# A change to a kernel

A Trainium2 kernel in raw Bass. Each change is traced through the code before it is run; then its result is given, and at the end why.

## The inputs

From the reference program:

~~~python
D_MODEL = 1024
BATCH = 1
SEQ = 512
DEPTH = 1
N_MEM = 256
D_MIX = D_MODEL
D_A = D_MIX // 4
D_B = D_MIX // 4
D_C = D_MIX // 2
H_A = 4
H_B = 4
H_C = 4
DH_A = D_A // H_A
DH_B = D_B // H_B
DH_C = D_C // H_C
CHUNK = 128
CONV_B = 31
CONV_C = 4
CONV_F = 3
N_XHEADS = 4
DH_X = D_MODEL // N_XHEADS
D_FF = ((8 * D_MODEL // 3 + 255) // 256) * 256
D_IN = 2 * D_A + 2 * D_B + 2 * D_C + 2 * H_C
RMS_EPS = 1e-6
LN_EPS = 1e-5
DEPTH_2 = 2
NSA_HEADS = 8
NSA_KV_GROUPS = 2
NSA_HPG = NSA_HEADS // NSA_KV_GROUPS
NSA_HEAD_DIM = 64
NSA_WIDTH = NSA_HEADS * NSA_HEAD_DIM
NSA_KV_WIDTH = NSA_KV_GROUPS * NSA_HEAD_DIM
NSA_N_KV = 6
CMP_BLOCK = 32
CMP_STRIDE = 16
SEL_BLOCK = 64
SEL_TOP_N = 16
WINDOW = 512
NSA_QBLOCK = 64
POOL_WINDOWS = (2, 4, 8, 16)
POOL_GROUPS = len(POOL_WINDOWS)
POOL_WIDTH = D_MODEL - NSA_WIDTH
POOL_GROUP_DIM = POOL_WIDTH // POOL_GROUPS
A_IN = NSA_WIDTH + NSA_N_KV * NSA_KV_WIDTH + 3 * NSA_HEADS + POOL_WIDTH
GLA_HEADS = 4
GLA_KEY_WIDTH = D_MODEL // 2
def setup_inputs(seed=0):
    out = dict(first_inputs(seed))
    for name, value in second_inputs(seed + 1).items():
        if name != "x":
            out[name + "_2"] = value
    return out
def setup_inputs(seed=0):
    import zlib
    import numpy as np
    out = dict(_drawn_inputs(seed))
    spreads = {}
    factors = {'b_igate': 64.0,
     'ln_a_g': 8.0,
     'ln_a_b': 8.0,
     'conv_b_b': 4.263,
     'gn_b_g': 8.0,
     'gn_b_b': 8.0,
     'conv_c_b': 3.972,
     'hn_c_g': 7.498,
     'skip_c': 8.0,
     'norm_x_g': 8.0,
     'norm_mem_g': 8.0,
     'norm_ffn_g': 4.052,
     'conv_f_b': 5.231,
     'a_cmp_pos_2': 7.066,
     'a_cmp_b1_2': 39.956,
     'c_gate_b_2': 5.258}
    for name, (base, spread) in spreads.items():
        noise = np.random.default_rng([zlib.crc32(name.encode()), seed]).standard_normal(out[name].shape)
        drawn = base * np.exp(spread * noise) if base else spread * noise
        out[name] = __import__('jax').numpy.asarray(drawn.astype(out[name].dtype))
    for name, factor in factors.items():
        out[name] = (out[name] * factor).astype(out[name].dtype)
    return out
~~~

## The kernel

This version passes the check below. Parts that the changes do not touch are left out, as marked.

~~~python
from contextlib import ExitStack
import numpy as np
import concourse.bass as bass
from concourse import mybir
F32 = mybir.dt.float32
F32R = mybir.dt.float32r
BF16 = mybir.dt.bfloat16
ACT = mybir.ActivationFunctionType
ALU = mybir.AluOpType
AX = mybir.AxisListType
P = 128
D = 1024
S = 512
MEM = 256
KC = D // P
# ... lines 16 to 18 left out
HID = 4096
GROUPS = HID // P // KC
CONV_B, CONV_C, CONV_F = 31, 4, 3
RING = 4
TILE = KC * P
RMS_EPS, LN_EPS = 1e-6, 1e-5
ALPHA = 4.0 ** 0.25
# ... lines 26 to 29 left out
STAGES = [("mix_in", 17), ("mem_kv", 16), ("mix_out", 8), ("xq", 8), ("xo", 8),
          ("glu0", 24), ("glu1", 24), ("glu2", 20),
          ("nsa_in", 15), ("nsa_out", 8), ("mlp_a", 64), ("gla_in", 25), ("gla_out", 8), ("mlp_b", 64)]
START, END = {}, {}
_at = 0
for _name, _n in STAGES:
    START[_name], END[_name] = _at, _at + _n
    _at += _n
# ... lines 38 to 43 stand in the diff
PARAMS = [("norm_mix_g", 8), ("norm_x_g", 8), ("norm_mem_g", 8), ("norm_ffn_g", 8), ("final_g", 8),
          ("ln1_g", 16), ("ln1_b", 16), ("ln2_g", 16), ("ln2_b", 16),
          ("conv_b_w", 2 * CONV_B), ("conv_b_b", 2), ("gn_b_g", 2), ("gn_b_b", 2),
          ("conv_c_w", 4 * CONV_C), ("conv_c_b", 4), ("hn_c_g", 4), ("skip_c", 4),
          ("conv_f_w", FC * CONV_F), ("conv_f_b", FC), ("pool_scale", 4), ("cmp_b1", 2), ("cmp_pos", 64),
          ("gate_b", 4), ("gla_g", 2), ("b_igate", 1), ("b_fgate", 1)]
CONSTS = [("ident", P), ("tri01", P), ("causal_neg", P), ("avg64", P), ("avg128", P), ("ones", P),
# ... lines 51 to 59 left out
def columns(table):
    at, out = 0, {}
# ... lines 62 to 76 left out
    def add(w, cols, k0=0, kc=KC):
        tiles.append(tile_of(w, k0, kc, cols))
# ... lines 79 to 142 left out
    for name, (at, n) in where.items():
# ... lines 144 to 205 left out
def memory_map(nc):
    m = {}
    at = 16512
    def place(name, shape, dtype, offset):
        m[name] = nc.alloc_sbuf_tensor_at(name, [P] + shape, dtype, offset=offset, align_bytes=4)[:]
    def region(nbytes):
        nonlocal at
        start = at
        at += nbytes
        return start
# ... lines 216 to 224 left out
    place("h", [KC, S], F32, region(4 * KC * S))
    x = region(8 * KC * S)
    place("x_hi", [KC, S], F32R, x)
    place("x_lo", [KC, S], F32R, x + 4 * KC * S)
    y = region(8 * KC * S)
    place("y_hi", [KC, S], F32R, y)
    place("y_lo", [KC, S], F32R, y + 4 * KC * S)
# ... lines 232 to 237 stand in the diff
    arena = fill(at, [("sq", [2, S]), ("xt", [2, S]), ("rstd", [S]), ("mean", [S])])
    end = nc.sbuf_usable_end
    a = fill(arena, [("mem_k", [KC, MEM]), ("mem_v", [2, D])])
    place("mem_in", [KC, MEM], F32, arena)
    fill(a, [("sum_sq", [S]), ("sum_h", [S])])
# ... lines 243 to 279 left out
class Program:
    def __init__(self, nc, ctx, dram):
        self.nc, self.ctx, self.dram = nc, ctx, dram
        self.m = memory_map(nc)
        self.acc = ctx.enter_context(nc.psum_tensor("acc", [P, RING, 512], F32))[:]
        self.misc = ctx.enter_context(nc.psum_tensor("misc", [P, 4, 512], F32))[:]
# ... lines 286 to 291 stand in the diff
        return self.sems[name]
    def view(self, name):
        for tensor, where in self.tables:
            if name in where:
                at, n = where[name]
                return tensor[:, at:at + n]
        raise KeyError(name)
    def col(self, name, c, rows=P):
        return self.view(name)[0:rows, c:c + 1]
class Own:
    def __init__(self, engine, sem, base=0):
        self.engine, self.sem, self.base, self.n = engine, sem, base, 0
    def mark(self, instruction):
        instruction.then_inc(self.sem, 1)
        self.n += 1
        return self.n
    def settle(self, n=None):
        self.engine.wait_ge(self.sem, self.base + (self.n if n is None else n))
    def link(self, instruction):
        self.mark(instruction)
        self.settle()
def blk(b, n=P):
    return slice(b * n, (b + 1) * n)
def bf(ap):
    return ap.bitcast(F32)
def tensor_program(pr, pe):
    nc, m, acc, misc, sem = pr.nc, pr.m, pr.acc, pr.misc, pr.sem
    mm, turn = nc.tensor.matmul, nc.tensor.transpose
    ident, ones = pr.view("ident"), pr.view("ones")
    x_hi, x_lo, y_hi, y_lo = m["x_hi"], m["x_lo"], m["y_hi"], m["y_lo"]
    def claim(t):
        pe.wait_ge(sem("weights_split"), t + 1)
        if not isinstance(t, int) or t >= RING:
            pe.wait_ge(sem("tile_out"), t - RING + 1)
    def dense(t, slot, hi, lo, kc=KC, n=S, ready=None, first=1, after=None):
        claim(t)
        out = acc[:, slot, 0:n]
        for k in range(kc):
            if ready:
                pe.wait_ge(sem(ready), first + k)
            mm(out, m["w_hi"][:, slot, k], hi[:, k, 0:n], start=k == 0, stop=False)
            mm(out, m["w_hi"][:, slot, k], lo[:, k, 0:n], start=False, stop=False)
            last = mm(out, m["w_lo"][:, slot, k], hi[:, k, 0:n], start=False, stop=k == kc - 1)
            if k == kc - 1:
                last.then_inc(sem("tile_done"), 1)
# ... lines 337 to 356 stand in the diff
        per = TILE // width
        tiles = KC // per
        for j in range(tiles):
            pe.wait_ge(sem("weights_split"), t0 + j + 1)
            w_hi, w_lo = (m[w][:, (t0 + j) % RING].rearrange("p k n -> p (k n)") for w in ("w_hi", "w_lo"))
            for b in range(blocks):
                per_bank = 512 // width
                first, final = b % per_bank == 0, b % per_bank == per_bank - 1
                if j == 0 and first:
                    pe.wait_ge(sem("tile_out"), t0 + b // per_bank - RING + 1)
                out = acc[:, (t0 + b // per_bank) % RING, blk(b % per_bank, width)]
                for i in range(per):
# ... lines 369 to 371 left out
                    last = mm(out, lo[:, k, blk(b)], w_hi[:, blk(i, width)], start=False,
                              stop=k == KC - 1 and final)
            last.then_inc(sem("tile_done"), 1)
    def stage(name, hi, lo, n, at=0, width=S, norm=None, ready=None):
        if norm:
            opening(START[name], START[name], norm)
        for i in range(3 if norm else 0, n):
            t = START[name] + at + i
# ... lines 380 to 391 stand in the diff
    opening(0, 0, "mix")
    pe.wait_ge(sem("norm_rstd"), 1)
    sum_squares("mem", MEM)
    stage("mix_in", x_hi, x_lo, 10, at=3)
    tokens(13, 256, x_hi, x_lo, TB)
    stage("mix_in", x_hi, x_lo, 2, at=15)
    pe.wait_ge(sem("norm_ready"), chunks_before("mem") + KC)
# ... lines 399 to 415 left out
        last = turn(misc[:, 3, blk(sb, 4)], m["z"][0:4, 0, blk(sb)], ident[0:4, 0:4])
# ... lines 417 to 420 left out
    def std_mean(i, src, avg, ready, count):
        pe.wait_ge(sem(ready), count)
        if i >= 2:
            pe.wait_ge(sem("std_centred"), i - 1)
        mm(misc[:, i % 2, :], pr.view(avg), src, start=True, stop=True).then_inc(sem("std_mean"), 1)
# ... lines 426 to 438 left out
    for head in range(4):
# ... lines 440 to 445 left out
        mm(misc[:, 0, :], wqkv[:, 0, head], xconv, start=True, stop=True).then_inc(sem("qkv"), 1)
        mm(misc[:, 1, :], wqkv[:, 1, head], xconv, start=True, stop=True).then_inc(sem("qkv"), 1)
        for tb in range(TB):
            at = CONV_C - 1 + tb * P
# ... lines 450 to 452 left out
        mm(misc[:, 3, :], row_sel[0:4, head], m["row_M"][0:4], start=True, stop=True).then_inc(sem("M_spread"), 1)
# ... lines 454 to 480 left out
    def x_scores(head):
        for tb in range(TB):
            i = 4 * head + tb
            if i == 0:
                pe.wait_ge(sem("tile_out"), END["xq"])
# ... lines 486 to 513 left out
    def glu_group(g, t0, n):
# ... lines 515 to 517 left out
        for c in range(KC):
            j = 2 * n + c
            dense(t0 + j, (START["glu0"] + j) % RING, y_hi, y_lo, kc=n,
                  ready="glu_hidden" if c == 0 else None, first=8 * g + 1)
# ... lines 522 to 526 left out
    t0 = START["nsa_in"]
    tokens(t0 + 5, 256, x_hi, x_lo, TB)
    def nsa_tile(j, after=None):
# ... lines 530 to 544 left out
        last = turn(misc[:, 2, tb * 32:tb * 32 + 24], m["gate_f"][0:24, blk(tb)], ident[0:24, 0:24])
# ... lines 546 to 576 left out
    pe.wait_ge(sem("tile_out"), END["nsa_in"])
# ... lines 578 to 596 left out
        bank = (0, 3, 1, 2)[tb]
# ... lines 598 to 640 left out
    pool_w = pr.view("pool_w").rearrange("p (g n) -> p g n", g=4)
    pe.wait_ge(sem("pool_r"), 4)
    pe.wait_ge(sem("n_exp"), 2 * len(BATCHES))
    for g in range(4):
        mm(acc[:, g, :], pool_w[:, g], m["u_n"][:, g, 16:], start=True, stop=True).then_inc(sem("pool_o"), 1)
# ... lines 646 to 654 stand in the diff
            dense(START[name] + c, (START[name] + c) % RING, y_hi, y_lo)
        sum_features(norm, 1)
        sum_squares(norm)
    def mlp_group(name, g, norm, hidden, next_norm=None):
        t0 = g * 16 + START[name]
        opening(t0, START[name], norm)
# ... lines 661 to 679 left out
    pe.wait_ge(sem("tile_out"), START["gla_in"] + 1)
    for head in range(4):
        mm(misc[:, head, :], gate_w2[0:16, head], m["a_g"][0:16], start=True, stop=True).then_inc(sem("gla_z"), 1)
    for part in range(4):
# ... lines 684 to 705 left out
        bank = misc[:, 3 * (tb // 2)] if head == 3 else acc[:, tb // 2]
        return bank[:, blk(tb % 2, 256)]
    def gla_out(head):
# ... lines 709 to 722 left out
    def gla_feature(head):
        pe.wait_ge(sem("gla_scaled"), head + 1)
        for e in range(2):
# ... lines 726 to 728 left out
            else:
                if head:
                    pe.wait_ge(sem("gla_y"), 2 * head - 1 + e)
# ... lines 732 to 735 left out
    pe.wait_ge(sem("tile_out"), END["gla_in"])
# ... lines 737 to 748 left out
    gla_out(2)
    gla_feature(2)
    gla_out(3)
    pe.wait_ge(sem("gla_y"), 6)
# ... lines 753 to 759 stand in the diff
    f = nc.scalar.activation
    z = m["z"]
    own = Own(act, sem("act_step"))
    def out(t, slot, dst, func=ACT.Copy, src=None, **more):
        act.wait_ge(sem("tile_done"), t + 1)
        f(dst, acc[:, slot] if src is None else src, func, **more).then_inc(sem("tile_out"), 1)
    def out_wide(t, last, dst, func=ACT.Copy, src=None):
        act.wait_ge(sem("tile_done"), last + 1)
        f(dst, acc[:, t % RING] if src is None else src, func).then_inc(sem("tile_out"), 1)
    def rsqrt(dst, src, scale, eps, name):
# ... lines 770 to 823 stand in the diff
    out(0, 0, z[0:4, 1], src=acc[32:36, 0])
    for c in range(4):
        out(1 + c, (1 + c) % RING, m["xc"][:, c, CONV_C - 1:])
    for c in range(2):
# ... lines 828 to 832 left out
    for i in range(2):
        out_wide(13 + i, 14, m["v_tok"][:, 2 * i:2 * i + 2], ACT.Gelu,
                 src=acc[:, (13 + i) % RING].rearrange("p (b n) -> p b n", b=2))
# ... lines 836 to 841 left out
    own.link(f(fr, fr, ACT.Identity, bias=pr.col("b_fgate", 0, 4)))
    own.link(f(rt, fr, ACT.Abs))
    own.link(f(rt, rt, ACT.Exp, scale=-1.0))
    f(rt, rt, ACT.Ln, bias=1.0).then_inc(sem("row_ln"), 1)
# ... lines 846 to 848 left out
    f(m["row_em"][0:4], m["row_em"][0:4], ACT.Exp, scale=-1.0).then_inc(sem("row_em"), 1)
# ... lines 850 to 852 left out
    for half in range(2):
        t = START["mem_kv"] + 8 + 4 * half
        out_wide(t, t + 3, m["mem_v"][:, 0, blk(half, 512)])
        f(m["mem_v"][:, 1, blk(half, 512)], acc[:, (t + 1) % RING], ACT.Copy).then_inc(sem("tile_out"), 3)
    act.wait_ge(sem("g_turned"), 1)
    f(m["g_col"], misc[:, 3, 0:16].rearrange("p (b h) -> p b h", b=TB), ACT.Copy).then_inc(sem("g_col"), 1)
    ring = [m["rstd"], m["mean"]]
    def std(i, src):
# ... lines 861 to 863 left out
        f(m["sq"][:, i % 2], src, ACT.Square).then_inc(sem("std_sq"), 1)
# ... lines 865 to 877 left out
    for head in range(4):
        for x, dst in enumerate((m["q_c"], m["k_c"], m["v_c"])):
            act.wait_ge(sem("qkv"), 3 * head + x + 1)
            src = misc[:, x, :] if x < 2 else misc[:, x, :].rearrange("p (b n) -> p b n", b=TB)
            f(dst, src, ACT.Copy).then_inc(sem("qkv_out"), 1)
        for sb in range(TB):
            act.wait_ge(sem("gap"), 4 * head + sb + 1)
            w = m["w_c"][:, sb, sb * P:]
            f(w, w, ACT.Exp, scale=-1.0).then_inc(sem("w_exp"), 1)
        act.wait_ge(sem("cell_sum"), head + 1)
        f(m["cell"][:, head], misc[:, 2, :], ACT.Copy).then_inc(sem("cell_out"), 1)
# ... lines 889 to 907 left out
    for head in range(4):
# ... lines 909 to 911 left out
        for mb in range(2):
            f(m["pt_x"][:, mb], misc[:, 2 + mb, :], ACT.Copy).then_inc(sem("xa_pt"), 1)
    residual_rms("ffn", START["xo"])
    def glu_group(g, t0, n, norm=None):
        act.wait_ge(sem("tile_out"), t0)
# ... lines 917 to 933 left out
    t0 = START["nsa_in"]
    out(t0, t0 % RING, m["gate_f"][0:24], ACT.Sigmoid, src=acc[0:24, t0 % RING])
    for dst, j in ((m["k_cmp"][:, 0], 1), (m["k_cmp"][:, 1], 2), (m["k_br"][:, 0], 3), (m["k_br"][:, 1], 4)):
        out(t0 + j, (t0 + j) % RING, dst)
    for i in range(2):
        out_wide(t0 + 5 + i, t0 + 6, m["v_br"].rearrange("p b r n -> p (b r) n")[:, blk(i, 8), 0:64],
                 src=acc[:, (t0 + 5 + i) % RING].rearrange("p (b n) -> p b n", n=64))
# ... lines 941 to 943 left out
    f(m["gate_t"], misc[:, 2, 0:P].rearrange("p (b n) -> p b n", b=TB)[:, :, 0:24], ACT.Copy).then_inc(sem("gate_t"), 1)
# ... lines 945 to 948 left out
    f(m["hid_v"][:, :, 0:N_CMP], misc[:, 0, 32:32 + N_CMP].unsqueeze(1).to_broadcast([P, 4, N_CMP]), ACT.Gelu_apprx_tanh,
      bias=pr.col("cmp_b1", 1)).then_inc(sem("cmp_act"), 1)
    out(t0 + 11, (t0 + 11) % RING, m["u_n"][:, 0, 16:])
    act.wait_ge(sem("cmp_kv"), 1)
    for g in range(2):
        f(m["kc"][blk(g, 64), g], misc[blk(g, 64), 1, 0:32], ACT.Copy).then_inc(sem("cmp_kv_out"), 1)
# ... lines 955 to 961 left out
    f(m["pct"][:, 0:4], misc[:, 1, :].rearrange("p (j n) -> p j n", j=4), ACT.Copy).then_inc(sem("cmp_pt"), 1)
    def n_exp(b):
        tb, br, c0, heads = BATCHES[b]
        n = (tb + 1) * P
        for g in range(2):
# ... lines 967 to 969 left out
            for i in range(heads):
                last = f(m["p_n"][:, b % 2, g, i * n:(i + 1) * n], acc[:, b % 2 * 2 + g, i * n:(i + 1) * n], ACT.Exp,
                         bias=m["n_neg"][:, b % 2, g, i:i + 1])
                if i == heads - 1:
                    last.then_inc(sem("n_exp"), 1)
    def n_high(tb):
        act.wait_ge(sem("n_y_turned"), tb + 1)
        f(m["y_hi"][:, 0:4, blk(tb)], misc[:, 0, :].rearrange("p (j n) -> p j n", j=4), ACT.Copy).then_inc(sem("n_y_high"), 1)
    n_exp(0)
    n_exp(1)
    for b in range(len(BATCHES)):
# ... lines 981 to 985 left out
        f(m["pt_n"][:, b % 2, 0, 0:n], misc[:, 0, 0:n], ACT.Copy).then_inc(sem("n_pt0"), 1)
# ... lines 987 to 990 left out
    for g in range(4):
        act.wait_ge(sem("pool_o"), g + 1)
        f(m["y_hi"][:, 4 + g], acc[:, g, :], ACT.Copy, scale=pr.col("pool_scale", g)).then_inc(sem("pool_high"), 1)
    n_high(TB - 1)
    residual_ln("ln1a", START["nsa_out"])
    def mlp(name, norm):
        hidden = sem(name + "_hidden")
        def up(g):
            for j in range(8):
                t, slot = g * 16 + (START[name] + j), (START[name] + j) % RING
                if j == 0:
                    act.wait_ge(sem("tile_out"), t)
# ... lines 1003 to 1010 left out
    t0 = START["gla_in"]
# ... lines 1012 to 1017 left out
    for head in range(4):
# ... lines 1019 to 1023 left out
        own.link(f(gt, gt, ACT.Exp, scale=-1.0))
        f(gt, gt, ACT.Ln, bias=1.0).then_inc(sem("gla_ln"), 1)
        act.wait_ge(sem("gla_b"), head + 1)
        f(gz, gb, ACT.Exp, scale=1.0 / 16).then_inc(sem("gla_exp"), 1)
        f(gt, gb, ACT.Exp, scale=-1.0 / 16).then_inc(sem("gla_exp"), 1)
# ... lines 1029 to 1031 left out
        f(gz, gz, ACT.Exp, scale=1.0 / 16).then_inc(sem("gla_exp"), 1)
# ... lines 1033 to 1041 left out
    def gla_kd(head):
# ... lines 1043 to 1045 left out
        f(m["kd_tok"][:, head % 2], misc[:, 3, :].rearrange("p (b n) -> p b n", b=TB), ACT.Copy).then_inc(sem("gla_kd"), 1)
    def o_bank(head, tb):
        bank = misc[:, 3 * (tb // 2)] if head == 3 else acc[:, tb // 2]
# ... lines 1049 to 1057 left out
    def gla_high(head):
        for e in range(2):
            act.wait_ge(sem("gla_y_turned"), 2 * head + e + 1)
            bank = misc[:, 1 + e] if head == 3 else acc[:, 2 + e]
            f(m["y_hi"][:, 2 * head + e], bank, ACT.Copy, scale=pr.col("gla_g", e)).then_inc(sem("gla_high"), 1)
# ... lines 1063 to 1076 left out
def vector_program(pr, dve):
    nc, m, acc, misc, sem = pr.nc, pr.m, pr.acc, pr.misc, pr.sem
    v = nc.vector
    z, h, xt = m["z"], m["h"], m["xt"]
    own = Own(dve, sem("dve_step"))
    def split(src, hi, lo, name, step=own):
        step.link(v.tensor_copy(hi, src))
        v.tensor_tensor(lo, src, bf(hi), ALU.subtract).then_inc(sem(name), 1)
    def add_squares(name, k, n=S):
# ... lines 1086 to 1199 stand in the diff
    rms("mem", m["mem_in"], "norm_mem_g", m["mn_hi"], m["mn_lo"], MEM)
    own.mark(v.memset(m["xc"][:, :, 0:CONV_C - 1], 0.0))
    own.mark(v.memset(m["b_in"][:, :, 0:CONV_B - 1], 0.0))
    dve.wait_ge(sem("const_in"), 16)
    dve.wait_ge(sem("small1_in"), 16)
    ws = pr.view("wsT").rearrange("p (h t) -> p h t", h=4)
    dve.wait_ge(sem("norm_ready"), 2 * KC)
# ... lines 1207 to 1214 left out
    dve.wait_ge(sem("tile_out"), 5)
    before = own.n
# ... lines 1217 to 1226 left out
    dve.wait_ge(sem("tile_out"), 9)
    for c in range(2):
        own.mark(v.tensor_tensor(m["b_in"][:, c, CONV_B - 1:], m["b_in"][:, c, CONV_B - 1:], z[:, 2 + c], ALU.mult))
    dve.wait_ge(sem("tile_out"), 15)
# ... lines 1231 to 1234 left out
        last = v.bn_aggr(m["v_mv"][:, tb], m["v_stats"][:, tb])
# ... lines 1236 to 1241 left out
    v.tensor_tensor_scan(row("row_F"), xt[0:4, 1], fr, 0.0, ALU.mult, ALU.add).then_inc(sem("rows"), 1)
    dve.wait_ge(sem("rows"), 1)
    v.tensor_tensor(li, li, row("row_F"), ALU.subtract).then_inc(sem("rows"), 1)
# ... lines 1245 to 1253 left out
    before = own.n - TB
# ... lines 1255 to 1259 left out
        last = v.tensor_tensor(vt[:, tb], vt[:, tb], pr.view("ln_a_b"), ALU.add)
    last.then_inc(sem("v_a_ready"), 1)
    before = own.n
# ... lines 1263 to 1278 left out
    def centre(i, src):
        dve.wait_ge(sem("std_mean"), i + 1)
        v.tensor_tensor(src, src, misc[:, i % 2, :], ALU.subtract).then_inc(sem("std_centred"), 1)
# ... lines 1282 to 1292 left out
    for head in range(4):
        dve.wait_ge(sem("M_spread"), head + 1)
        for sb in range(TB):
            v.tensor_scalar(m["w_c"][:, sb, sb * P:], misc[:, 3, sb * P:], m["g_col"][:, sb, head:head + 1], 0.0,
                            ALU.subtract, ALU.max).then_inc(sem("gap"), 1)
# ... lines 1298 to 1365 left out
    dve.wait_ge(sem("norm_ready"), chunks_before("ffn") + KC)
    conv_w = pr.view("conv_f_w").rearrange("p (j f) -> p j f", j=CONV_F)
    conv_bias = pr.view("conv_f_b")
    def glu_group(g, t0, n, step, norm=None):
# ... lines 1370 to 1373 left out
        for j in range(n):
            t = t0 + 2 * j
            slot = (START["glu0"] + 2 * j) % RING
            src, dst = m["g_in"][:, j % 2], m["g_act"][:, j % 2]
            dve.wait_ge(sem("tile_out"), t + 1)
# ... lines 1379 to 1384 left out
            dve.wait_ge(sem("tile_out"), t + 2)
            step.link(v.tensor_tensor(xt[:, j % 2], dst, z[:, (slot + 1) % RING], ALU.mult))
            split(xt[:, j % 2], m["y_hi"][:, j], m["y_lo"][:, j], "glu_hidden", step)
        def add(c):
            take(t0 + 2 * n + c, (START["glu0"] + 2 * n + c) % RING, c)
        if norm:
            residual_rms(norm, add)
        else:
            for c in range(KC):
                add(c)
# ... lines 1395 to 1401 stand in the diff
    for i in range(2):
        dve.wait_ge(sem("tile_out"), t0 + 2 + i)
        halves = m["k_cmp"][:, i].rearrange("p (b j) -> p b j", j=CMP_STRIDE)
        for half in range(2):
# ... lines 1406 to 1439 left out
    for half in range(2):
# ... lines 1441 to 1446 left out
        v.tensor_tensor(flat, flat, spread(mx), ALU.subtract).then_inc(sem("cmp_gap"), 1)
# ... lines 1448 to 1489 left out
    def n_low(tb):
        dve.wait_ge(sem("n_y_high"), tb + 1)
        v.tensor_tensor(m["y_lo"][:, 0:4, blk(tb)], misc[:, 0, :].rearrange("p (j n) -> p j n", j=4),
                        bf(m["y_hi"][:, 0:4, blk(tb)]), ALU.subtract).then_inc(sem("n_y"), 2)
    inv = pr.view("pool_inv").rearrange("p (g t) -> p g t", g=4)
    def pool_step(g, k):
        u = m["u_n"][:, g]
        summed = m["pool_s"][:, g % 2]
        other = m["pool_s"][:, (g + 1) % 2]
        if k <= g:
            d = 2 ** k
            lo = 2 * d - 1
            src = u if k == 0 else m["pool_s"][:, (k - 1) % 2]
# ... lines 1503 to 1518 left out
    dve.wait_ge(sem("tile_out"), END["nsa_in"])
# ... lines 1520 to 1532 left out
            n_low(tb - 1)
    n_norm(7)
    for g in range(4):
        dve.wait_ge(sem("pool_high"), g + 1)
# ... lines 1537 to 1562 stand in the diff
    per_chunk = gb.rearrange("p (n c) -> p n c", c=GLA_CHUNK)
    for head in range(4):
        dve.wait_ge(sem("gla_ln"), head + 1)
        own.link(v.scalar_tensor_tensor(gz, gz, 0.0, gt, ALU.min, ALU.subtract))
        v.tensor_tensor_scan(gb, pr.view("keep"), gz, 0.0, ALU.mult, ALU.add).then_inc(sem("gla_b"), 1)
# ... lines 1568 to 1576 left out
    dve.wait_ge(sem("tile_out"), END["gla_in"])
# ... lines 1578 to 1600 left out
        bank = misc[:, 3 * (tb // 2)] if head == 3 else acc[:, tb // 2]
# ... lines 1602 to 1612 left out
    def gla_low(head):
        for e in range(2):
            c = 2 * head + e
            bank = misc[:, 1 + e] if head == 3 else acc[:, 2 + e]
            dve.wait_ge(sem("gla_high"), c + 1)
            v.scalar_tensor_tensor(m["y_lo"][:, c], bank, pr.col("gla_g", e), bf(m["y_hi"][:, c]),
                                   ALU.mult, ALU.subtract).then_inc(sem("gla_y"), 1)
# ... lines 1620 to 1624 left out
    gla_scale(1)
    gla_local(3)
    gla_low(1)
    gla_scale(2)
# ... lines 1629 to 1635 stand in the diff
    def split(slot, t, turn):
        pool.wait_ge(sem("weights_in%d" % slot), turn * 16)
        if not isinstance(t, int) or t >= RING:
            pool.wait_ge(sem("tile_done"), t - RING + 1)
        pool.sem_inc(sem("tile_claimed"), 1)
        hi = m["w_hi"][:, slot].rearrange("p k n -> p (k n)")
        nc.gpsimd.tensor_scalar(hi, m["raw"][:, slot], 1.0, 0.0, ALU.mult, ALU.add).then_inc(sem("weights_high"), 1)
        pool.wait_ge(sem("weights_high"), t + 1)
        nc.gpsimd.tensor_tensor(m["w_lo"][:, slot].rearrange("p k n -> p (k n)"), m["raw"][:, slot], bf(hi),
                                ALU.subtract).then_inc(sem("weights_split"), 1)
    for slot in range(RING):
        split(slot, slot, 1)
    with pool.Fori(1, N_TILES // RING) as r:
        for slot in range(RING):
            split(slot, r * RING + slot, r + 1)
    for slot in range(N_TILES % RING):
        split(slot, N_TILES // RING * RING + slot, N_TILES // RING + 1)
def sync_program(pr, sp):
    m, sem, dram = pr.m, pr.sem, pr.dram
    for half in range(2):
        k = blk(half, HALF)
        sp.dma_start(m["h"][:, k], dram["x"][:, k]).then_inc(sem("x_in%d" % half), 16)
    sp.dma_start(m["const"], dram["const"]).then_inc(sem("const_in"), 16)
    sp.dma_start(m["par"], dram["par"]).then_inc(sem("par_in"), 16)
    rounds = N_TILES // RING
    stream = dram["weights"][0:rounds * RING].rearrange("(r j) p n -> r j p n", j=RING)
    for slot in range(RING):
        sp.dma_start(m["raw"][:, slot], dram["weights"][slot]).then_inc(sem("weights_in%d" % slot), 16)
    sp.dma_start(m["mem_in"], dram["mem"]).then_inc(sem("mem_in"), 16)
    with sp.Fori(1, rounds) as r:
        for slot in range(RING):
            sp.wait_ge(sem("weights_split"), r * RING + (slot - RING + 1))
            sp.dma_start(m["raw"][:, slot], stream[bass.ds(r, 1), slot].rearrange("a p n -> p (a n)"))\
                .then_inc(sem("weights_in%d" % slot), 16)
    for slot in range(N_TILES % RING):
        sp.wait_ge(sem("weights_split"), (rounds - 1) * RING + slot + 1)
# ... lines 1672 to 1678 stand in the diff
    with ExitStack() as ctx:
        pr = Program(nc, ctx, dram)
        block = ctx.enter_context(nc.Block())
        @block.sync
        def _(sp):
            sync_program(pr, sp)
        @block.gpsimd
        def _(pool):
            gpsimd_program(pr, pool)
        @block.scalar
        def _(act):
            scalar_program(pr, act)
        @block.vector
        def _(dve):
            vector_program(pr, dve)
        @block.tensor
        def _(pe):
# ... lines 1696 to 1712 left out
~~~

## The check

Each version is built for the chip and then run in the instruction-level simulator with its race detector on. The run must end, and the outputs must be finite and agree with the reference within bounds. A version can fail by a data race, a semaphore race, a deadlock, NaN or inf, wrong values, a read of memory that it has not written, or a refusal by the build. The simulator fills memory that was never written with NaN and refuses most reads of bytes that still belong to an earlier tile. The race detector takes semaphore waits and drains, with what follows from them, as order. Queue order serves between TensorE's matmuls and transposes, except in the row-tile case below; on another engine it does not order a compute instruction's write after an earlier compute instruction's read, whatever the distance. It also counts as data races, when nothing orders them, two engines on one PSUM bank and 32-partition quadrant, reads included; two matmuls from different row tiles of one tiling mode into one bank and quadrant; and two Pool instructions in which different Q7 cores both read or both write the same 16 partitions, the cores being counted from each operand's start partition. A wait on an engine's compute instruction covers its earlier compute instructions. Most reads of SBUF or PSUM bytes last written under another tensor's name are refused, padding included.

## Change 1, to the kernel above

~~~diff
--- before.py
+++ after.py
@@ -38,6 +38,9 @@
 N_TILES = _at
 NORMS = ["mix", "mem", "xat", "ffn", "fin", "ln1a", "ln2a", "ln1b", "ln2b"]
 LAYER_NORMS = NORMS[5:]
+KEPT = ["fin", "ln1a", "ln2a", "ln1b"]
+BEFORE_STAGE = {"mix": "mix_in", "xat": "xq", "ffn": "glu0", "fin": "nsa_in", "ln1a": "mlp_a", "ln2a": "gla_in",
+                "ln1b": "mlp_b", "ln2b": "mix_in"}
 HALF = KC // 2
 def chunks_before(name):
     return KC * NORMS.index(name)
@@ -232,6 +235,7 @@
     place("z", [RING, S], F32, region(4 * RING * S))
     place("const", [columns(CONSTS)[1]], F32, region(4 * columns(CONSTS)[1]))
     place("par", [columns(PARAMS)[1]], F32, region(4 * columns(PARAMS)[1] + 8))
+    place("alpha_b", [32], F32, region(4 * 32))
     small = region(4 * max(columns(SMALL1)[1], columns(SMALL2)[1]))
     place("small1", [columns(SMALL1)[1]], F32, small)
     place("small2", [columns(SMALL2)[1]], F32, small)
@@ -286,6 +290,11 @@
         self.sems = {}
         self.tables = [(self.m["const"], columns(CONSTS)[0]), (self.m["par"], columns(PARAMS)[0]),
                        (self.m["small1"], columns(SMALL1)[0]), (self.m["small2"], columns(SMALL2)[0])]
+    def norm_banks(self, name, n=S):
+        if name == "mem":
+            return self.misc[:, 0, MEM:2 * MEM], self.misc[:, 0, 0:n], [self.misc[:, b, 0:n] for b in (3, 1, 2)]
+        fourth = (START[BEFORE_STAGE[name]] + 3) % RING
+        return self.misc[:, 2], self.misc[:, 1], [self.misc[:, 3], self.misc[:, 1], self.acc[:, fourth]]
     def sem(self, name):
         if name not in self.sems:
             self.sems[name] = self.ctx.enter_context(self.nc.semaphore(name))
@@ -337,20 +346,23 @@
             if after:
                 after(k)
     def opening(t0, first_tile, norm):
-        opening_of(t0, first_tile, x_hi, x_lo, "norm_ready", chunks_before(norm))
-    def opening_of(t0, first_tile, hi, lo, ready, before, also=None):
+        opening_of(t0, first_tile, x_hi, x_lo, "norm_high", "norm_ready", chunks_before(norm))
+        if norm in KEPT:
+            pe.wait_ge(sem("norm_kept"), KC * (KEPT.index(norm) + 1))
+    def opening_of(t0, first_tile, hi, lo, high, ready, before, also=None):
         slots = [(first_tile + j) % RING for j in range(3)]
         for j in range(3):
             claim(t0 + j)
         for k in range(KC):
             if also:
                 also(k)
+            pe.wait_ge(sem(high), before + k + 1)
+            for slot in slots:
+                mm(acc[:, slot], m["w_hi"][:, slot, k], hi[:, k], start=k == 0, stop=False)
+                mm(acc[:, slot], m["w_lo"][:, slot, k], hi[:, k], start=False, stop=False)
             pe.wait_ge(sem(ready), before + k + 1)
             for slot in slots:
-                out = acc[:, slot]
-                mm(out, m["w_hi"][:, slot, k], hi[:, k], start=k == 0, stop=False)
-                mm(out, m["w_hi"][:, slot, k], lo[:, k], start=False, stop=False)
-                last = mm(out, m["w_lo"][:, slot, k], hi[:, k], start=False, stop=k == KC - 1)
+                last = mm(acc[:, slot], m["w_hi"][:, slot, k], lo[:, k], start=False, stop=k == KC - 1)
                 if k == KC - 1:
                     last.then_inc(sem("tile_done"), 1)
     def tokens(t0, width, hi, lo, blocks):
@@ -380,12 +392,10 @@
             dense(t, t % RING, hi, lo, n=width, ready=ready if i == 0 else None)
     def sum_squares(name, n=S):
         pe.wait_ge(sem("norm_added"), chunks_before(name) + KC)
-        mm(misc[:, 1, 0:n], ones, m["sum_sq"][:, 0:n], start=True, stop=True).then_inc(sem("norm_summed"), 1)
+        mm(pr.norm_banks(name, n)[1], ones, m["sum_sq"][:, 0:n], start=True, stop=True).then_inc(sem("norm_summed"), 1)
     def sum_features(name, part):
         i = LAYER_NORMS.index(name)
         pe.wait_ge(sem("ln_sum"), 2 * i + part + 1)
-        if part:
-            pe.wait_ge(sem("ln_mean_out"), 3 * i + 1)
         mm(misc[:, 0, :], ones, m["sum_h"], start=True, stop=True).then_inc(sem("ln_mean"), 1)
     pe.wait_ge(sem("const_in"), 16)
     sum_squares("mix")
@@ -646,9 +656,9 @@
     n_feature(TB - 1, len(BATCHES))
     pe.wait_ge(sem("n_pool"), 8)
     pe.wait_ge(sem("n_y"), 8)
-    def normed_stage(name, norm, ready=None, also=None):
+    def normed_stage(name, norm, high=None, ready=None, also=None):
         if ready:
-            opening_of(START[name], START[name], y_hi, y_lo, ready, 0, also)
+            opening_of(START[name], START[name], y_hi, y_lo, high, ready, 0, also)
         for c in range(3 if ready else 0, KC):
             if c == HALF + 1:
                 sum_features(norm, 0)
@@ -753,7 +763,7 @@
     def turn_last(k):
         if k == 6:
             gla_feature(3)
-    normed_stage("gla_out", "ln1b", "gla_y", turn_last)
+    normed_stage("gla_out", "ln1b", "gla_high", "gla_y", turn_last)
     mlp("mlp_b", "ln1b", "mlp_b_hidden", "ln2b")
 def scalar_program(pr, act):
     nc, m, acc, misc, sem = pr.nc, pr.m, pr.acc, pr.misc, pr.sem
@@ -770,54 +780,74 @@
         own.link(f(dst, src, ACT.Ln, bias=eps, scale=scale))
         f(dst, dst, ACT.Exp, scale=-0.5).then_inc(sem(name), 1)
     def square(name, k, src, n=S):
-        if k >= 2:
+        if k >= 3:
             act.wait_ge(sem("norm_added"), chunks_before(name) + k - 1)
-        f(m["sq"][:, k % 2, 0:n], src[:, k], ACT.Square).then_inc(sem("norm_sq"), 1)
+        dst = m["sq"][:, k % 2, 0:n] if k else pr.norm_banks(name, n)[0]
+        f(dst, src[:, k], ACT.Square).then_inc(sem("norm_sq"), 1)
+    def high_chunks(name, high, keep):
+        before = chunks_before(name)
+        for k in range(KC + 1):
+            if k < KC:
+                act.wait_ge(sem("norm_scaled"), before + k + 1)
+                high(k)
+            if k and keep:
+                act.wait_ge(sem("norm_ready"), before + k)
+                keep(k - 1)
     def logs():
         nc.scalar.preload_act_table_set("natural_log_exp_and_others")
-    def rms_rstd(name, n=S):
-        logs()
+    def rms_rstd(name, hi, n=S):
+        rstd, summed, banks = pr.norm_banks(name, n)
         act.wait_ge(sem("norm_summed"), NORMS.index(name) + 1)
-        rsqrt(m["rstd"][:, 0:n], misc[:, 1, 0:n], 1.0 / D, RMS_EPS, "norm_rstd")
+        rsqrt(rstd, summed, 1.0 / D, RMS_EPS, "norm_rstd")
+        def high(k):
+            f(hi[:, k], banks[k % 3], ACT.Copy).then_inc(sem("norm_high"), 1)
+        def keep(k):
+            f(m["h"][:, k], banks[k % 3], ACT.Copy, scale=ALPHA).then_inc(sem("norm_kept"), 1)
+        high_chunks(name, high, keep if name in KEPT else None)
     def residual_rms(name, t0):
         logs()
         for k in range(KC):
             act.wait_ge(sem("tile_out"), t0 + k + 1)
             square(name, k, m["h"])
-        rms_rstd(name)
+        rms_rstd(name, m["x_hi"])
     def residual_ln(name, t0):
         logs()
         i = LAYER_NORMS.index(name)
-        act.wait_ge(sem("ln_mean"), 2 * i + 1)
-        f(m["mean"], misc[:, 0, :], ACT.Copy, scale=1.0 / (HALF * P)).then_inc(sem("ln_mean_out"), 1)
         for k in range(HALF):
             act.wait_ge(sem("ln_centred"), HALF * i + k + 1)
             square(name, k, m["h"])
         for k in range(HALF, KC):
             act.wait_ge(sem("tile_out"), t0 + k + 1)
             square(name, k, m["h"])
+        rstd, _, banks = pr.norm_banks(name)
         act.wait_ge(sem("ln_mean"), 2 * i + 2)
-        f(m["mean"], misc[:, 0, :], ACT.Copy, scale=1.0 / D).then_inc(sem("ln_mean_out"), 1)
-        act.wait_ge(sem("norm_added"), chunks_before(name) + KC)
-        f(m["sq"][:, 0], misc[:, 0, :], ACT.Square, scale=1.0 / D).then_inc(sem("ln_mean_out"), 1)
+        act.wait_ge(sem("norm_added"), chunks_before(name) + KC - 1)
+        f(m["sq"][:, 0], misc[:, 0, :], ACT.Square, scale=1.0 / D).then_inc(sem("ln_mean_sq"), 1)
         act.wait_ge(sem("ln_var"), i + 1)
-        rsqrt(m["rstd"], m["rstd"], 1.0, LN_EPS, "norm_rstd")
+        rsqrt(rstd, rstd, 1.0, LN_EPS, "norm_rstd")
         bias, at = name[:3] + "_b", KC * (name[3] == "b")
-        for k in range(KC):
-            act.wait_ge(sem("ln_scaled"), KC * i + k + 1)
-            b = pr.col(bias, at + k)
-            f(m["h"][:, k], m["xt"][:, k % 2], ACT.Identity, bias=b).then_inc(sem("ln_out"), 1)
-            if name != LAYER_NORMS[-1]:
-                f(m["x_hi"][:, k], m["xt"][:, k % 2], ACT.Identity, bias=b).then_inc(sem("ln_out"), 1)
+        alpha_b = m["alpha_b"][:, 16 * (name[2] == "2"):]
+        def high(k):
+            f(m["x_hi"][:, k], banks[k % 3], ACT.Identity, bias=pr.col(bias, at + k)).then_inc(sem("norm_high"), 1)
+        def keep(k):
+            f(m["h"][:, k], banks[k % 3], ACT.Identity, scale=ALPHA, bias=alpha_b[:, at + k:at + k + 1])\
+                .then_inc(sem("norm_kept"), 1)
+        def final(k):
+            f(m["h"][:, k], banks[k % 3], ACT.Identity, bias=pr.col(bias, at + k)).then_inc(sem("out_ready"), 1)
+        if name in KEPT:
+            high_chunks(name, high, keep)
+        else:
+            high_chunks(name, final, None)
     act.dma_start(m["small1"], pr.dram["small1"]).then_inc(sem("small1_in"), 16)
+    logs()
     for k in range(KC):
         act.wait_ge(sem("x_in%d" % (k // HALF)), 16)
         square("mix", k, m["h"])
-    rms_rstd("mix")
+    rms_rstd("mix", m["x_hi"])
     act.wait_ge(sem("mem_in"), 16)
     for k in range(KC):
         square("mem", k, m["mem_in"], MEM)
-    rms_rstd("mem", MEM)
+    rms_rstd("mem", m["mn_hi"], MEM)
     act.wait_ge(sem("par_in"), 16)
     act.wait_ge(sem("tile_done"), 1)
     own.mark(f(z[0:4, 0], acc[0:4, 0], ACT.Identity, bias=pr.col("b_igate", 0, 4)))
@@ -1086,114 +1116,112 @@
         if k == 0:
             return
         before = chunks_before(name)
+        running = pr.norm_banks(name, n)[0]
         dve.wait_ge(sem("norm_sq"), before + k + 1)
-        total, sq = m["sum_sq"][:, 0:n], m["sq"][:, :, 0:n]
-        if k == 1:
-            if before:
-                dve.wait_ge(sem("norm_summed"), NORMS.index(name))
-            v.tensor_tensor(total, sq[:, 0], sq[:, 1], ALU.add).then_inc(sem("norm_added"), 2)
-        else:
+        if k > 1:
             dve.wait_ge(sem("norm_added"), before + k)
-            v.tensor_tensor(total, total, sq[:, k % 2], ALU.add).then_inc(sem("norm_added"), 1)
-    def rms(name, src, gain, hi, lo, n=S, keep=False):
-        def place(k):
-            return src[:, k] if keep else xt[:, k % 2, 0:n]
+        elif before:
+            dve.wait_ge(sem("norm_summed"), NORMS.index(name))
+        v.tensor_tensor(running if k < KC - 1 else m["sum_sq"][:, 0:n], running, m["sq"][:, k % 2, 0:n], ALU.add)\
+            .then_inc(sem("norm_added"), 1 if k > 1 else 2)
+    def scaled_chunks(name, scale, low, also=None):
+        before = chunks_before(name)
+        kept = KC * KEPT.index(name) if name in KEPT else None
+        dve.wait_ge(sem("norm_rstd"), NORMS.index(name) + 1)
+        for k in range(KC):
+            if k >= 3:
+                if low:
+                    dve.wait_ge(sem("norm_ready"), before + k - 2)
+                else:
+                    dve.wait_ge(sem("out_ready"), k - 2)
+                if kept is not None:
+                    dve.wait_ge(sem("norm_kept"), kept + k - 2)
+            scale(k).then_inc(sem("norm_scaled"), 1)
+            if also:
+                also(k)
+            if k and low:
+                dve.wait_ge(sem("norm_high"), before + k)
+                low(k - 1).then_inc(sem("norm_ready"), 1)
+        if low:
+            dve.wait_ge(sem("norm_high"), before + KC)
+            low(KC - 1).then_inc(sem("norm_ready"), 1)
+    def rms(name, src, gain, hi, lo, n=S):
+        rstd, _, banks = pr.norm_banks(name, n)
         def scale(k):
-            return own.mark(v.scalar_tensor_tensor(place(k), src[:, k], pr.col(gain, k), m["rstd"][:, 0:n],
-                                                   ALU.mult, ALU.mult))
-        before = chunks_before(name)
-        dve.wait_ge(sem("norm_rstd"), NORMS.index(name) + 1)
-        scaled = scale(0)
-        for k in range(KC):
-            own.settle(scaled)
-            high = own.mark(v.tensor_copy(hi[:, k], place(k)))
-            if k + 1 < KC:
-                if k:
-                    dve.wait_ge(sem("norm_ready"), before + k)
-                scaled = scale(k + 1)
-            own.settle(high)
-            v.tensor_tensor(lo[:, k], place(k), bf(hi[:, k]), ALU.subtract).then_inc(sem("norm_ready"), 1)
+            return v.scalar_tensor_tensor(banks[k % 3], src[:, k], pr.col(gain, k), rstd, ALU.mult, ALU.mult)
+        def low(k):
+            return v.tensor_tensor(lo[:, k], banks[k % 3], bf(hi[:, k]), ALU.subtract)
+        scaled_chunks(name, scale, low)
     def residual_rms(name, add):
         for k in range(KC):
             add(k)
             if k >= 2:
                 add_squares(name, k - 1)
         add_squares(name, KC - 1)
-    def residual_ln(name, t0, prescale, add):
+    def residual_ln(name, t0, add):
         i = LAYER_NORMS.index(name)
-        total, mean = m["sum_h"], m["mean"]
+        total, part, sums = m["sum_h"], misc[:, 3, :], misc[:, 0, :]
+        rstd, summed, banks = pr.norm_banks(name)
         for k in range(HALF):
-            add(k)
-            if k == 0:
-                continue
-            dve.wait_ge(sem("tile_out"), t0 + k + 1)
-            if k == 1:
-                if i:
-                    dve.wait_ge(sem("ln_mean"), 2 * i)
-                own.link(v.tensor_tensor(total, h[:, 0], h[:, 1], ALU.add))
-            elif k < HALF - 1:
-                own.link(v.tensor_tensor(total, total, h[:, k], ALU.add))
-            else:
-                v.tensor_tensor(total, total, h[:, k], ALU.add).then_inc(sem("ln_sum"), 1)
-        dve.wait_ge(sem("ln_mean_out"), 3 * i + 1)
+            add(k, part if k == 0 else None)
+            if k:
+                dve.wait_ge(sem("tile_out"), t0 + k + 1)
+                if k < HALF - 1:
+                    own.link(v.tensor_tensor(part, part, h[:, k], ALU.add))
+                else:
+                    v.tensor_tensor(total, part, h[:, k], ALU.add).then_inc(sem("ln_sum"), 1)
+        dve.wait_ge(sem("ln_mean"), 2 * i + 1)
         for k in range(HALF):
-            v.tensor_tensor(h[:, k], h[:, k], mean, ALU.subtract).then_inc(sem("ln_centred"), 1)
+            v.scalar_tensor_tensor(h[:, k], sums, -1.0 / (HALF * P), h[:, k], ALU.mult, ALU.add)\
+                .then_inc(sem("ln_centred"), 1)
         for k in range(HALF, KC):
-            shifted = own.mark(v.scalar_tensor_tensor(h[:, k], h[:, k], prescale, mean, ALU.mult, ALU.subtract))
-        own.mark(v.scalar_tensor_tensor(total, mean, -float(HALF), total, ALU.mult, ALU.add))
-        for k in range(1, HALF):
-            add_squares(name, k)
+            own.mark(v.scalar_tensor_tensor(h[:, k], sums, -1.0 / (HALF * P), h[:, k], ALU.mult, ALU.add))
+        own.mark(v.scalar_tensor_tensor(part, sums, -1.0 / P, total, ALU.mult, ALU.add))
         own.settle()
         for k in range(HALF, KC):
-            add(k, plain=True)
+            add(k)
             dve.wait_ge(sem("tile_out"), t0 + k + 1)
             if k < KC - 1:
-                own.link(v.tensor_tensor(total, total, h[:, k], ALU.add))
+                own.link(v.tensor_tensor(part, part, h[:, k], ALU.add))
             else:
-                v.tensor_tensor(total, total, h[:, k], ALU.add).then_inc(sem("ln_sum"), 1)
+                v.tensor_tensor(total, part, h[:, k], ALU.add).then_inc(sem("ln_sum"), 1)
+            if k == HALF:
+                for early in range(1, HALF):
+                    add_squares(name, early)
             add_squares(name, k)
         gain, at = name[:3] + "_g", KC * (name[3] == "b")
         dve.wait_ge(sem("norm_summed"), NORMS.index(name) + 1)
-        dve.wait_ge(sem("ln_mean_out"), 3 * i + 3)
-        v.scalar_tensor_tensor(m["rstd"], misc[:, 1, :], 1.0 / D, m["sq"][:, 0], ALU.mult, ALU.subtract)\
-            .then_inc(sem("ln_var"), 1)
+        dve.wait_ge(sem("ln_mean_sq"), i + 1)
+        v.scalar_tensor_tensor(rstd, summed, 1.0 / D, m["sq"][:, 0], ALU.mult, ALU.subtract).then_inc(sem("ln_var"), 1)
         def centre(k):
-            return own.mark(v.tensor_tensor(h[:, k], h[:, k], mean, ALU.subtract))
-        last_norm = name == LAYER_NORMS[-1]
-        outs = 1 if last_norm else 2
-        before = KC * 2 * i
+            return own.mark(v.scalar_tensor_tensor(h[:, k], sums, -1.0 / D, h[:, k], ALU.mult, ALU.add))
         centred = [centre(k) for k in range(3)]
-        dve.wait_ge(sem("norm_rstd"), NORMS.index(name) + 1)
-        def rest(k):
-            dve.wait_ge(sem("ln_out"), before + 2 * (k + 1))
-            v.tensor_tensor(m["x_lo"][:, k], h[:, k], bf(m["x_hi"][:, k]), ALU.subtract).then_inc(sem("norm_ready"), 1)
-        for k in range(KC):
+        def scale(k):
             own.settle(centred[k])
-            if k >= 2:
-                dve.wait_ge(sem("ln_out"), before + outs * (k - 1))
-            v.scalar_tensor_tensor(xt[:, k % 2], h[:, k], pr.col(gain, at + k), m["rstd"], ALU.mult, ALU.mult)\
-                .then_inc(sem("ln_scaled"), 1)
+            return v.scalar_tensor_tensor(banks[k % 3], h[:, k], pr.col(gain, at + k), rstd, ALU.mult, ALU.mult)
+        def next_centre(k):
             if k + 3 < KC:
                 centred.append(centre(k + 3))
-            if k and not last_norm:
-                rest(k - 1)
-        if not last_norm:
-            rest(KC - 1)
-    def take(t, slot, c, scale=1.0):
+        def low(k):
+            return v.scalar_tensor_tensor(m["x_lo"][:, k], banks[k % 3], pr.col(name[:3] + "_b", at + k),
+                                          bf(m["x_hi"][:, k]), ALU.add, ALU.subtract)
+        scaled_chunks(name, scale, low if name in KEPT else None, next_centre)
+    def take(t, slot, c, first=None):
         dve.wait_ge(sem("tile_out"), t)
         dve.wait_ge(sem("tile_done"), t + 1)
-        if scale == 1.0:
-            v.tensor_tensor(h[:, c], acc[:, slot], h[:, c], ALU.add).then_inc(sem("tile_out"), 1)
-        else:
-            v.scalar_tensor_tensor(h[:, c], h[:, c], scale, acc[:, slot], ALU.mult, ALU.add).then_inc(sem("tile_out"), 1)
-    def stage_add(name, scale=1.0):
-        def add(k, plain=False):
+        if first is not None:
+            own.link(v.tensor_tensor(first, acc[:, slot], h[:, c], ALU.add))
+        v.tensor_tensor(h[:, c], acc[:, slot], h[:, c], ALU.add).then_inc(sem("tile_out"), 1)
+    def stage_add(name):
+        def add(k, first=None):
             t = START[name] + k
-            take(t, t % RING, k, 1.0 if plain else scale)
+            take(t, t % RING, k, first)
         return add
     for k in range(1, KC):
         add_squares("mix", k)
     dve.wait_ge(sem("par_in"), 16)
+    for j, bias in enumerate(("ln1_b", "ln2_b")):
+        own.mark(v.tensor_scalar(m["alpha_b"][:, blk(j, 16)], pr.view(bias), ALPHA, None, ALU.mult))
     rms("mix", h, "norm_mix_g", m["x_hi"], m["x_lo"])
     for k in range(1, KC):
         add_squares("mem", k, MEM)
@@ -1395,7 +1423,7 @@
     with dve.Fori(0, 2) as g:
         glu_group(g, g * 24 + START["glu0"], 8, Own(dve, sem("glu_step"), g * 32))
     glu_group(2, START["glu2"], 6, Own(dve, sem("glu_tail_step")), "fin")
-    rms("fin", h, "final_g", m["x_hi"], m["x_lo"], keep=True)
+    rms("fin", h, "final_g", m["x_hi"], m["x_lo"])
     t0 = START["nsa_in"]
     pos = pr.view("cmp_pos").rearrange("p (i j) -> p i j", i=2)
     own.mark(v.memset(m["u_n"][:, :, 0:16], 0.0))
@@ -1537,26 +1565,23 @@
         v.scalar_tensor_tensor(m["y_lo"][:, 4 + g], acc[:, g, :], pr.col("pool_scale", g), bf(m["y_hi"][:, 4 + g]),
                                ALU.mult, ALU.subtract).then_inc(sem("n_pool"), 2)
     n_low(TB - 1)
-    residual_ln("ln1a", START["nsa_out"], ALPHA, stage_add("nsa_out", ALPHA))
+    residual_ln("ln1a", START["nsa_out"], stage_add("nsa_out"))
     def mlp(name, norm):
         hidden = name + "_hidden"
-        for k in range(KC):
-            own.mark(v.tensor_scalar(h[:, k], h[:, k], ALPHA, None, ALU.mult))
-        own.settle()
         def up(g, step):
             for j in range(8):
                 t, slot = g * 16 + (START[name] + j), (START[name] + j) % RING
                 dve.wait_ge(sem("tile_out"), t + 1)
                 step.link(v.tensor_tensor(xt[:, j % 2], z[:, slot], z[:, slot], ALU.mult))
                 split(xt[:, j % 2], m["y_hi"][:, j], m["y_lo"][:, j], hidden, step)
-        def down(g, c):
-            take(g * 16 + (START[name] + 8 + c), (START[name] + 8 + c) % RING, c)
+        def down(g, c, first=None):
+            take(g * 16 + (START[name] + 8 + c), (START[name] + 8 + c) % RING, c, first)
         with dve.Fori(0, GROUPS - 1) as g:
             up(g, Own(dve, sem(name + "_step"), g * 16))
             for c in range(KC):
                 down(g, c)
         up(GROUPS - 1, own)
-        residual_ln(norm, START[name] + 16 * (GROUPS - 1) + 8, 1.0, lambda c, plain=False: down(GROUPS - 1, c))
+        residual_ln(norm, START[name] + 16 * (GROUPS - 1) + 8, lambda c, first=None: down(GROUPS - 1, c, first))
     mlp("mlp_a", "ln2a")
     t0 = START["gla_in"]
     gz, gt, gb = m["gz"], m["gt"], m["gb"]
@@ -1629,7 +1654,7 @@
     gla_low(2)
     gla_scale(3)
     gla_low(3)
-    residual_ln("ln1b", START["gla_out"], ALPHA, stage_add("gla_out", ALPHA))
+    residual_ln("ln1b", START["gla_out"], stage_add("gla_out"))
     mlp("mlp_b", "ln2b")
 def gpsimd_program(pr, pool):
     nc, m, sem = pr.nc, pr.m, pr.sem
@@ -1672,7 +1697,7 @@
         sp.dma_start(m["raw"][:, slot], dram["weights"][rounds * RING + slot])\
             .then_inc(sem("weights_in%d" % slot), 16)
     for k in range(KC):
-        sp.wait_ge(sem("ln_out"), 2 * KC * (len(LAYER_NORMS) - 1) + k + 1)
+        sp.wait_ge(sem("out_ready"), k + 1)
         sp.dma_start(dram["out"][:, k], m["h"][:, k]).then_inc(sem("stored"), 16)
     sp.wait_ge(sem("stored"), 16 * KC)
 def build(nc, dram):
~~~

### Trace

1. The diff by hunk.
 - `KEPT`, `BEFORE_STAGE`: names only.
 - `alpha_b`: 128 new bytes per partition.
 - `norm_banks`: misc 2 (rstd and running), misc 1 (sum), a ring of misc 3, misc 1 and acc[fourth]. `mem` uses both halves of misc 0 and the ring misc 3, 1, 2.
 - PE: `opening_of` waits a `high` semaphore, then `ready`; `norm_kept` wait added; `sum_features` loses the `ln_mean_out` wait; `gla_out` passes `gla_high`.
 - ACT: square 0 goes to PSUM; `high_chunks`, `keep`, `final`; `ln_mean_sq`.
 - DVE: `add_squares`, `scaled_chunks`, `rms`, `residual_ln`, `take(first)`; ALPHA pass removed.
 - SP: waits `out_ready`.

2. Bank numbers. Starts from `STAGES`: mix_in 0, xq 41, glu0 57, nsa_in 125, mlp_a 148, gla_in 212, mlp_b 245. The fourth slots are 3, 0, 0, 0, 3, 3, 0, and ln2b gives 3. Opening slots are 0-2 for starts 0, 148, 212 and 1-3 for 41, 57, 125, 245. So acc[fourth] never meets an opening's bank. Its last tile was taken by DVE before the norm (40, 56, 124, 147, 211, 244; for ln2b 307, as 308 is slot 0).

3. Can PE refill acc[fourth], misc 3 or misc 1 too early? At k=7 `opening_of` waits `ready` at before+8, i.e. `low(7)`, which itself followed `norm_high` before+8. For a kept norm, `pe.wait_ge(sem("norm_kept"), KC * (KEPT.index(norm) + 1))` adds `keep(7)`. Counts: fin 8, ln1a 16, ln2a 24, ln1b 32. In the mlp loops the repeated waits are already met. The exact opening calls for glu and nsa_in are left out.

4. The chunk ring by hand, kept norm. DVE scale 0 and scale 1, waits high 1, low 0 gives ready 1; scale 2, high 2, low 1. ACT high 0, high 1, ready 1, keep 0. DVE k=3 waits ready 1 and kept 1, then overwrites misc 3, which ACT and DVE have both finished. k=7 waits ready 5 and kept 5, covering chunk 4 in misc 1. ACT at k=8 waits ready 8, given by `low(7)`. Within one bank the order is scale, high, low, keep, each waited for, so no two engines share a bank and there is no cycle. Misc 2 is only read by DVE meanwhile.

5. The final norm has `low=None`. DVE k=3 waits `out_ready` 1, k=7 waits 5; ACT `final` produces 8. SP waits k+1. ln2b increments neither norm_high nor norm_ready, and it is last in `NORMS`, so no later count shifts.

6. Squares. k=0 goes to the running bank, k=1 to sq[1], k=2 to sq[0]; k=3 waits `norm_added` before+2, which is exactly the increment of add 1 (`1 if k > 1 else 2`). k=7 waits before+6, add 5, the last reader of sq[1]. Across norms, ACT passed norm_summed or ln_var. Does the running bank start busy? Square 0 follows tile_out or ln_centred of the stage; the earlier DVE reads of misc 2 precede that through PE. Closed.

7. `mem` against `mix`. ACT writes misc[0,256:] while DVE works on misc 3, 1, 2 and acc 3: distinct banks. DVE adds mem only after rms mix. PE writes misc[0,0:256] after norm_added 16, when ACT and DVE are done there; ACT then computes rstd. DVE scale 2 overwrites misc 2, mix's rstd, after norm_high 8 covered mix scale 7. PE's next misc work follows `norm_ready` at mem+8.

8. Does ACT now stall PE in a circle at the start? ACT waits in high_chunks("mem") before any tile output. DVE's rms mem needs no tile_out, and PE issues `sum_squares("mem", MEM)` straight after the opening, before tile 4's claim. No circle.

9. `residual_ln` sums. k=0: `take` links misc 3 = acc + h0, then updates h0. k=1, 2 linked; k=3 writes sum_h and ln_sum. DVE waits ln_mean 2i+1. First-half centring uses sums/512. Four chunks lose 4·mean = sums/128, matching `-1.0 / P`. Second-half h is already ALPHA-scaled, so plain subtraction is right. At k=7 sum_h is rewritten, after PE's first read.

10. Removed waits. The old `dve.wait_ge(sem("ln_mean"), 2 * i)` protected sum_h from PE's previous read: DVE passed `ln_mean_sq` i, and ACT had waited ln_mean 2i before it. PE's second sum overwrites misc 0: DVE's reads precede ln_sum 2i+2 by `own.settle()`, and ACT no longer reads the first mean. Closed.

11. Does postponing `early` deadlock? ACT square 3 waits norm_added 2, issued after take 4. PE computes tile 4 before `sum_features` at `c == HALF + 1`, which needs only take 3. Take 4 completes, then adds 1-3, then square 4. It moves.

12. Mean square: ACT waits norm_added before+7, add 6, the last reader of sq[0]. DVE's ln_var writes misc 2 after norm_summed. Centring at -1/D reads misc 0 after ln_mean_sq, so ACT's read of that bank is over.

13. Operand legality. The Trainium skill's PSUM page says VectorE may take at most one tensor input from PSUM. Running+sq, part+h, sums with h, h with rstd, bank with x_hi, summed with sq[0], acc+h: each has one. All PSUM writes are fp32.

14. Values. Kept h was unscaled and multiplied by ALPHA later in stage_add, in residual_ln's `prescale` or in mlp; now keep writes ALPHA·x, or ALPHA·x + ALPHA·b. Offsets are 16 for ln2 and 8 for the b layer, matching `blk(j, 16)`. xat and ffn leave h alone, as before. `alpha_b` is written by DVE after par_in and ordered by norm_scaled. `low` subtracts hi from bank+b: same residue.

15. Opening reorder: start is the first product at k=0, stop the last lo product, three separate banks. The products are the same three. For gla, `gla_high` reaches c+1 per chunk; gla_feature(3) at k=6 comes before the gla_high 7 wait, with gla_y 6 already met, so no circle.

16. Next take after keep: PE held norm_kept before the tiles that are taken, so tile_done orders h for DVE. The removed mlp settle guarded only the h scaling; xt's old readers are covered by the norm waits. SBUF grows by 128 bytes; the total cannot be formed.

17. Weighing: every traced reuse is closed. The riskiest new access is DVE's overwrite of the ring bank at k+3 while ACT may still keep it, closed by `dve.wait_ge(sem("norm_kept"), kept + k - 2)`. Residual risk lies in unseen lines and the arena's size. The forecast is a pass.

Verdict before the run: it passes the check (chance of passing: 83 in 100).

### Result

The version passed the check.

## Why change 1 passed

A near version failed with a data race:

~~~text
PsumBankConflict: PSUM bank conflict (core 0): DVE READ(misc) and the earlier Activation READ(misc) both use PSUM bank 7, partitions 0-31, and nothing orders them: the earlier instruction is Activation instruction #278 and engine DVE is only synchronized with Activation instructions through #277.
Prior Instruction I-924 : ACT Activation out=[dt.float32@h_52_set:[[4096, 128], [1, 512]]] in=[dt.float32@misc_set+1536:[[2048, 128], [1, 512]], 0, 1.4142135623730951, 0] func=ActivationFunctionType.Copy  update:S[norm_kept]++1
[cut]
~~~

From that version to this one (the hunks that bear on the fault; 8 others are left out):

~~~diff
--- before.py
+++ after.py
@@ -781,15 +785,24 @@
         dst = m["sq"][:, k % 2, 0:n] if k else pr.norm_banks(name, n)[0]
         f(dst, src[:, k], ACT.Square).then_inc(sem("norm_sq"), 1)
+    def high_chunks(name, high, keep):
+        before = chunks_before(name)
+        for k in range(KC + 1):
+            if k < KC:
+                act.wait_ge(sem("norm_scaled"), before + k + 1)
+                high(k)
+            if k and keep:
+                act.wait_ge(sem("norm_ready"), before + k)
+                keep(k - 1)
     def logs():
         nc.scalar.preload_act_table_set("natural_log_exp_and_others")
     def rms_rstd(name, hi, n=S):
-        _, summed, rstd, banks = pr.norm_banks(name, n)
+        rstd, summed, banks = pr.norm_banks(name, n)
         act.wait_ge(sem("norm_summed"), NORMS.index(name) + 1)
         rsqrt(rstd, summed, 1.0 / D, RMS_EPS, "norm_rstd")
-        for k in range(KC):
-            act.wait_ge(sem("norm_scaled"), chunks_before(name) + k + 1)
-            f(hi[:, k], banks[k % 2], ACT.Copy).then_inc(sem("norm_high"), 1)
-            if name in KEPT:
-                f(m["h"][:, k], banks[k % 2], ACT.Copy, scale=ALPHA).then_inc(sem("norm_kept"), 1)
+        def high(k):
+            f(hi[:, k], banks[k % 3], ACT.Copy).then_inc(sem("norm_high"), 1)
+        def keep(k):
+            f(m["h"][:, k], banks[k % 3], ACT.Copy, scale=ALPHA).then_inc(sem("norm_kept"), 1)
+        high_chunks(name, high, keep if name in KEPT else None)
     def residual_rms(name, t0):
         logs()
@@ -815,12 +828,15 @@
         bias, at = name[:3] + "_b", KC * (name[3] == "b")
         alpha_b = m["alpha_b"][:, 16 * (name[2] == "2"):]
-        for k in range(KC):
-            act.wait_ge(sem("norm_scaled"), chunks_before(name) + k + 1)
-            if name in KEPT:
-                f(m["x_hi"][:, k], banks[k % 2], ACT.Identity, bias=pr.col(bias, at + k)).then_inc(sem("norm_high"), 1)
-                f(m["h"][:, k], banks[k % 2], ACT.Identity, scale=ALPHA, bias=alpha_b[:, at + k:at + k + 1])\
-                    .then_inc(sem("norm_kept"), 1)
-            else:
-                f(m["h"][:, k], banks[k % 2], ACT.Identity, bias=pr.col(bias, at + k)).then_inc(sem("out_ready"), 1)
+        def high(k):
+            f(m["x_hi"][:, k], banks[k % 3], ACT.Identity, bias=pr.col(bias, at + k)).then_inc(sem("norm_high"), 1)
+        def keep(k):
+            f(m["h"][:, k], banks[k % 3], ACT.Identity, scale=ALPHA, bias=alpha_b[:, at + k:at + k + 1])\
+                .then_inc(sem("norm_kept"), 1)
+        def final(k):
+            f(m["h"][:, k], banks[k % 3], ACT.Identity, bias=pr.col(bias, at + k)).then_inc(sem("out_ready"), 1)
+        if name in KEPT:
+            high_chunks(name, high, keep)
+        else:
+            high_chunks(name, final, None)
     act.dma_start(m["small1"], pr.dram["small1"]).then_inc(sem("small1_in"), 16)
     logs()
~~~

The weak place is a ring bank that both ACT and DVE read. In a kept norm, chunk k is read by `high(k)` and `keep(k)` on ACT and by `low(k)` on DVE. The message's rule is that two engines on one PSUM bank and partition group need an order, reads included; the Trainium skill's PSUM page also counts reads against reads as a collision.

In the near version ACT issued the high copy and then the `norm_kept` copy of the same bank with no wait between them. DVE's side of the near version is not printed; if its low step waited for `norm_high` alone, as it does here, nothing ordered it against that second copy. The message fits this: Activation #278 reads misc+1536 (misc 3, reported as PSUM bank 7) and increments `norm_kept`, while DVE is synchronised only through #277, likely the high copy. The DVE instruction is not named; likely it is `low(0)`.

Here `high_chunks` puts `act.wait_ge(sem("norm_ready"), before + k)` in front of `keep(k - 1)`, and `low(k - 1)` is what raises that count. The bank's order is therefore scale, high, low, keep. `dve.wait_ge(sem("norm_kept"), kept + k - 2)` then holds scale k, which reuses the bank of chunk k-3. High k could already precede keep k-1 with two banks; the third lets DVE scale chunk k+1 before keep k-1 is done. PE's `norm_kept` wait after the opening keeps the next stage off these banks.

On a chip. No chip run of this version is shown, and a pass in the simulator leaves that open.

The trace in hindsight. The forecast was right. Step 4 decided it: it runs the ring by hand, has ACT wait ready 1 before keep 0, and finds scale, high, low, keep "each waited for", which is the order missing in the near version. Step 17 names the DVE overwrite at k+3 as the riskiest access; the near version already raised `norm_kept` (its waits on it are not printed), and what it failed on was not an overwrite but a read of the bank by DVE, likely low, against ACT's keep. Step 11's "adds 1-3, then square 4" is false: square 4 waits `norm_added` at before+3, which add 2 raises. The other counts agree with the code. Step 3 leaves the glu and nsa_in opening calls open and step 16 the SBUF total; the pass settles both for the simulator and build.

To carry over. When a change lets ACT and DVE both read one PSUM bank and 32-partition quadrant, order every pair of their accesses there, reads included: a semaphore on ACT's first read does not cover a second ACT read issued after it.
